# A change to a kernel

A Trainium2 kernel in raw Bass. Each change is traced through the code before it is run; then its result is given, and at the end why.

## The inputs

From the reference program:

~~~python
D_MODEL = 1024
BATCH = 1
SEQ = 256
DEPTH = 2
GRID_W = 64
CTX_LEN = 256
N_MIXERS = 2
N_HEADS = 16
HEAD_DIM = D_MODEL // N_HEADS
NA_KH = 8
NA_KW = 16
NA_QCB = NA_KW
NA_KCB = 2 * NA_KW
WA_KV_HEADS = 4
WA_GROUPS = N_HEADS // WA_KV_HEADS
WA_WINDOW = 128
WA_BLOCK = 128
D_FF = 2816
FFN_RES = 0.5
ROPE_BASE = 10000.0
N_MOD = 9
ALPHA = (2 * DEPTH) ** 0.25
BETA = (8 * DEPTH) ** -0.25
LN_EPS = 1e-5
NEG_INF = -1e30
N_NA_LAYERS = (DEPTH + 1) // 2
N_WA_LAYERS = DEPTH // 2
EPS = 1e-6
FFN_DIM = 1408
Q_BLOCK = 128
SB_HEADS = 4
SB_HEAD_DIM = 64
SB_WIDTH = SB_HEADS * SB_HEAD_DIM
ML_HEADS = 4
ML_HEAD_DIM = 128
ML_WIDTH = ML_HEADS * ML_HEAD_DIM
ML_CHUNK = 128
ML_CONV = 4
ML_FORGET_BIAS_LO = 3.0
ML_FORGET_BIAS_HI = 6.0
MLA_HEADS = 4
MLA_NOPE = 64
MLA_ROPE = 32
MLA_QK = MLA_NOPE + MLA_ROPE
MLA_V = 64
MLA_WIDTH = MLA_HEADS * MLA_V
MLA_Q_RANK = 256
MLA_KV_RANK = 128
ROPE_THETA = 10000.0
N_BRANCH = 3
N_IN = sum(w for _, w in SEGMENTS)
_drawn_inputs = setup_inputs
def setup_inputs(seed=0):
    out = dict(first_inputs(seed))
    for name, value in second_inputs(seed + 1).items():
        if name != "x":
            out[name + "_2"] = value
    return out
def setup_inputs(seed=0):
    import zlib
    import numpy as np
    out = dict(_drawn_inputs(seed))
    spreads = {}
    factors = {'b_mod': 4.81,
     'na_rpb': 8.0,
     'wa_sinks': 8.0,
     'ffn1_norm_2': 4.368,
     'mix_norm_2': 3.165,
     'ml_conv_b_2': 50.69,
     'ml_out_norm_2': 7.252,
     'mla_q_norm_2': 8.0,
     'mla_kv_norm_2': 8.0,
     'mla_q_gain_2': 8.0,
     'mla_k_gain_2': 8.0,
     'ffn2_norm_2': 5.486}
    for name, (base, spread) in spreads.items():
        noise = np.random.default_rng([zlib.crc32(name.encode()), seed]).standard_normal(out[name].shape)
        drawn = base * np.exp(spread * noise) if base else spread * noise
        out[name] = __import__('jax').numpy.asarray(drawn.astype(out[name].dtype))
    for name, factor in factors.items():
        out[name] = (out[name] * factor).astype(out[name].dtype)
    return out
~~~

## The kernel

This version passes the check below. Parts that the changes do not touch are left out, as marked.

~~~python
from contextlib import ExitStack
import numpy as np
import concourse.bass as bass
from concourse import mybir
P = 128
D = 1024
KC = D // P
S = 256
T2 = 2 * S
FF = 2816
HALF = FF // 2
FC = HALF // P
FF2 = 1408
NH = 16
HD = 64
GRID_W = 64
# ... lines 17 to 22 left out
START_CHUNKS = 2 * KC
# ... lines 24 to 26 left out
QK = 96
# ... lines 28 to 38 left out
    def up(self, label=None):
        self.n += 1
        if label is not None:
            self.book[(self.name, label)] = self.n
        return self.sem, 1
    def here(self):
        return self.sem, self.n
    def at(self, *label):
        label = label[0] if len(label) == 1 else label
        if (self.name, label) not in self.book:
            self.book.setdefault("missing", set()).add((self.name, label))
        return self.sem, self.book.get((self.name, label), 1)
def columns(*widths):
    at, out = 0, {}
# ... lines 53 to 58 left out
CONSTW, N_CONSTW = columns(("rope_cos", S), ("rope_sin", S))
# ... lines 60 to 63 left out
VEC2, N_VEC2 = columns(("ffn1_norm", KC), ("mix_norm", KC), ("ffn2_norm", KC), ("b_sbq", 2), ("b_sbk", 2),
                       ("b_mlqk", 8), ("b_mlo", 4), ("b_cq", 2), ("b_ckv", 1), ("b_kr", 1), ("b_gates", 24),
                       ("conv_w", 32), ("conv_b", 8), ("ml_gain", 4), ("q_norm", 2), ("kv_norm", 1),
                       ("q_gain", 1), ("k_gain", 1))
# ... lines 68 to 73 left out
        at, n = cols[name]
# ... lines 75 to 128 left out
    phases = {}
    def ffn(name, arrays, at, halves):
        for half in range(halves):
# ... lines 132 to 152 left out
    for ph in phases.values():
        ph.u0 = u
        u += ph.n
    return phases
def build(nc, A, book):
    phases = plan()
# ... lines 159 to 161 left out
    def sb(name, shape, dt=F32, scope=ctx):
        return scope.enter_context(nc.sbuf_tensor(name, shape, dt))
# ... lines 164 to 167 left out
    banks = ctx.enter_context(nc.psum_tensor("banks", [P, 8, 512], F32))
    raw = [sb(f"raw{i}", [P, FC * 256]) for i in range(2)]
    whi = [sb(f"whi{i}", [P, FC * 256], F32R) for i in range(2)]
    wlo = [sb(f"wlo{i}", [P, FC * 256], F32R) for i in range(2)]
    h = sb("h", [P, KC, T2])
    squares = sb("squares", [P, 2, T2])
    sums = sb("sums", [P, 2, T2])
    scaled = sb("scaled", [P, 2, T2])
    full_u = sb("full_u", [P, 2, T2])
    rstd = sb("rstd", [P, T2])
    var = sums[:, 0]
    k1 = sb("k1", [P, N_CONST1])
    small = sb("small", [P, 160])
    v2 = sb("v2", [P, 2, N_VEC2])
    vX1 = sb("vX1", [P, KC])
    vX0 = sb("vX0", [P, KC])
# ... lines 184 to 190 left out
    vS1 = sb("vS1", [P, 7, KC, 2], scope=block1)
    vS0 = sb("vS0", [P, 7, KC, 2], scope=block1)
# ... lines 193 to 195 left out
    uhi = sb("uhi", [P, KC, T2], F32R, scope=block1)
    ulo = sb("ulo", [P, KC, T2], F32R, scope=block1)
# ... lines 198 to 200 left out
    fhi = sb("fhi", [P, FC, T2], F32R, scope=ffn1_mem)
    flo = sb("flo", [P, FC, T2], F32R, scope=ffn1_mem)
# ... lines 203 to 255 left out
    def c(name):
        table, cols = next((t, n) for t, n in ((k1, CONST1), (window_tables, CONSTW), (k2, CONST2)) if name in n)
        at, n = cols[name]
        return table[:, at:at + n]
    def vec2(l, name, k=0, n=1):
        at = VEC2[name][0] + k
# ... lines 262 to 266 left out
    product = sem("product_done")
    evicted = sem("product_evicted")
# ... lines 269 to 284 left out
    f_silu, f_hi, f_split = sem("ffn_silu_done"), sem("ffn_hidden_hi_done"), sem("ffn_hidden_split_done")
    PE_, ACT_, DVE_, POOL_ = tally("pe_step"), tally("act_step"), tally("dve_step"), tally("pool_step")
    f_scaled, f_full = sem("ffn_gate_scaled"), sem("ffn_hidden_done")
    vec2_loaded = sem("block2_vectors_loaded")
# ... lines 289 to 299 left out
    def split_hi(act, u, it=None, early=False):
        if u >= n_units or (it is None and u in split_early and not early):
            return
        act.wait_ge(landed[u % 2], plus(16 * (u // 2 + 1), 16, it))
        if u >= 2:
            act.wait_ge(product, plus(2 * (u - 1), 4, it))
        act.copy(whi[u % 2][:, 0:unit_size[u]], raw[u % 2][:, 0:unit_size[u]]).then_inc(hi_done, 1)
    def split_lo(dve, u, it=None, early=False):
        if u >= n_units or (it is None and u in split_early and not early):
            return
        n = unit_size[u]
        dve.wait_ge(hi_done, plus(u + 1, 2, it))
        dve.tensor_tensor(wlo[u % 2][:, 0:n], raw[u % 2][:, 0:n], whi[u % 2][:, 0:n].bitcast(F32),
                          ALU.subtract).then_inc(lo_done, 1)
# ... lines 314 to 316 left out
    def split_hi_piece(act, u, piece):
        a = split_piece(u, piece)
        if piece == 0:
            act.wait_ge(landed[u % 2], 16 * (u // 2 + 1))
            act.wait_ge(product, 2 * (u - 1))
        ins = act.copy(whi[u % 2][:, a], raw[u % 2][:, a])
        if piece:
            ins.then_inc(hi_done, 1)
        else:
            ins.then_inc(*ACT_.up(("first half hi", u)))
    def split_lo_piece(dve, u, piece):
        a = split_piece(u, piece)
        if piece:
            dve.wait_ge(hi_done, u + 1)
        else:
            dve.wait_ge(*ACT_.at("first half hi", u))
        ins = dve.tensor_tensor(wlo[u % 2][:, a], raw[u % 2][:, a], whi[u % 2][:, a].bitcast(F32), ALU.subtract)
        if piece:
            ins.then_inc(lo_done, 1)
        else:
            ins.then_inc(*DVE_.up(("first half lo", u)))
    def split_lo_half(dve, u, piece):
        a = split_piece(u, piece)
        dve.wait_ge(hi_done, u + 1)
        ins = dve.tensor_tensor(wlo[u % 2][:, a], raw[u % 2][:, a], whi[u % 2][:, a].bitcast(F32), ALU.subtract)
        if piece:
# ... lines 343 to 350 stand in the diff
        if pairs:
            with e.Fori(0, pairs) as it:
                for j in range(2):
                    one(ph.u0 + first + j, 2 * it + (first + j), it)
        for i in range(first + 2 * pairs, ph.n):
            one(ph.u0 + i, i, None)
    def start_unit(pe, u, it=None, per=2):
        pe.wait_ge(lo_done, plus(u + 1, per, it))
        if u >= 2:
            pe.wait_ge(evicted, plus(u - 1, per, it))
    def bank(u, half):
        return 2 * (u % 2) + half
    def cols(t, u, k, a, b):
        return t[u % 2][:, k * 256 + a:k * 256 + b]
    def feature_major(pe, u, half, chunks, x_hi, x_lo, T, out=None, arrived=None):
        out = banks[:, bank(u, half), 0:T] if out is None else out
        for n, k in enumerate(chunks):
            if arrived is not None:
                pe.wait_ge(*arrived(k))
            w_hi, w_lo = cols(whi, u, k, half * P, half * P + P), cols(wlo, u, k, half * P, half * P + P)
# ... lines 371 to 374 left out
    def chunk_product(pe, u, half, k, x_hi, x_lo, T):
        out = banks[:, bank(u, half), 0:T]
        w_hi, w_lo = cols(whi, u, k, half * P, half * P + P), cols(wlo, u, k, half * P, half * P + P)
# ... lines 378 to 381 left out
    def part_product(pe, u, half, k, x_hi, x_lo, part, start, stop):
        a, b = PARTS[part]
        out = banks[:, bank(u, half), a:b]
        w_hi, w_lo = cols(whi, u, k, half * P, half * P + P), cols(wlo, u, k, half * P, half * P + P)
# ... lines 386 to 398 left out
        for cc in range(4, KC):
# ... lines 400 to 405 left out
        for bank_, summed, last, ready, name in (
                (4 + 2 * part, sums[:, 0, a:b], h[:, KC - 1, a:b], h_ready(s, KC - 1, part), "mean"),
                (5 + 2 * part, sums[:, 1, a:b], squares[:, (KC - 1) % 2, a:b], ACT_.at("sq", s, KC - 1, part), "means")):
# ... lines 409 to 426 left out
    def first_two_units_pe(pe, ph, s):
        u0, u1 = ph.u0, ph.u0 + 1
        first_latents_pe(pe, u0, s)
        start_unit(pe, u1)
        for half in range(2):
            part_unit(pe, u1, half, KC, uhi, ulo, 0)
        for k in range(KC):
            pe.wait_ge(*DVE_.at("u", s, k, 1))
            for half in range(2):
                mm = part_product(pe, u0, half, k, uhi, ulo, 1, k == 0, k == KC - 1)
                if k == KC - 1:
# ... lines 438 to 445 stand in the diff
            for v in (u,):
                for half in range(2):
                    out = banks[:, bank(v, half), 0:T]
                    w_hi, w_lo = (cols(t, v, k, half * P, half * P + P) for t in (whi, wlo))
                    pe.matmul(out, w_hi, x_hi[:, k, 0:T], start=(k == 0), stop=False)
                    pe.matmul(out, w_hi, x_lo[:, k, 0:T], start=False, stop=False)
                    mm = pe.matmul(out, w_lo, x_hi[:, k, 0:T], start=False, stop=(k == KC - 1))
                    if k == KC - 1:
                        mm.then_inc(product, 1)
            if s == 7 and k >= SQUARES_BEHIND:
                square_mean_pe(pe, k - SQUARES_BEHIND)
        if s == 7:
            for k in range(KC - SQUARES_BEHIND, KC):
                square_mean_pe(pe, k)
# ... lines 460 to 470 left out
    MOD_FIRST = {"L0.ffn0.in0": 16, "L0.ffn0.out0": 32, "L0.ffn0.in1": 44, "L0.q": 60, "L0.k": 64, "L0.ffn1.in0": 72,
# ... lines 472 to 474 left out
    def mod_load(pool, n, it=None):
# ... lines 476 to 478 left out
    def mod_loads(pool, name):
        first = MOD_FIRST[name]
        count = 2 * KC if ".in" in name else KC // 2 if name == "L0.q" else 4 * MODS_PER_UNIT[name]
        if first == START_CHUNKS:
            for n in range(first, first + 2):
                mod_load(pool, n)
            first, count = first + 2, count - 2
# ... lines 486 to 488 left out
    def mod_products(dve, n, it=None, source=None, ready=None):
        source_of_start = source is not None
        source = mod_slot[:, n % 2] if source is None else source
        ready = (mod_landed[n % 2], plus(16 * ((n - START_CHUNKS) // 2 + 1), 32, it)) if ready is None else ready
# ... lines 493 to 503 left out
        def chunk(n):
            i = n % START_SLOTS
            if n >= START_SLOTS:
                sp.wait_ge(*PE_.at("scale column", n - START_SLOTS))
            sp.dma_start(scale_start[:, i], A["w_mod_scale"][n]).then_inc(scale_landed[i], 16)
            if n >= START_SLOTS:
                sp.wait_ge(mod_done, 2 * (n - START_SLOTS + 1))
            sp.dma_start(shift_start[:, i], A["w_mod"][n]).then_inc(shift_landed[i], 16)
# ... lines 512 to 543 left out
        def chunk(u, k):
            for half in range(2):
                out = banks[:, bank(u, half), :]
                w_hi, w_lo = (cols(t, u, k, half * P, half * P + P) for t in (whi, wlo))
                pe.matmul(out, w_hi, uhi[:, k, :], start=(k == 0), stop=False)
                pe.matmul(out, w_hi, ulo[:, k, :], start=False, stop=False)
                mm = pe.matmul(out, w_lo, uhi[:, k, :], start=False, stop=(k == KC - 1))
                if k == KC - 1:
                    mm.then_inc(product, 1)
# ... lines 553 to 567 left out
        at = VEC1["b_mod"][0] + n
# ... lines 569 to 602 left out
        first, last = chunks[0] * KC, (chunks[-1] + 1) * KC
        mv = mods[:].rearrange("p l m v -> p (l m) v")[:, first:last]
        at = VEC1["b_mod"][0]
        bias = v1[:, at + first:at + last].rearrange("p (m o) -> p m o", o=1)
# ... lines 607 to 647 left out
        for cc in range(KC):
# ... lines 649 to 656 left out
        for cc in ccs:
# ... lines 658 to 661 left out
    def sums_pool(pool, s, T, source, mean):
        for cc in range(KC - 1):
            if mean:
                pool.wait_ge(*source(cc))
                if cc == 0:
                    pool.tensor_copy(sums[:, 0, 0:T], h[:, 0, 0:T]).then_inc(*POOL_.up(("sum", s, cc)))
                else:
                    pool.wait_ge(*POOL_.at("sum", s, cc - 1))
                    pool.tensor_tensor(sums[:, 0, 0:T], sums[:, 0, 0:T], h[:, cc, 0:T], ALU.add)\
                        .then_inc(*POOL_.up(("sum", s, cc)))
            pool.wait_ge(*ACT_.at("sq", s, cc))
            if cc == 0:
                pool.tensor_copy(sums[:, 1, 0:T], squares[:, 0, 0:T]).then_inc(*POOL_.up(("sq sum", s, cc)))
            else:
# ... lines 676 to 715 stand in the diff
    def layer_input_act(act, s, T, ready, scale, shift, x_hi, src=None):
        for cc in range(KC):
            if ready is not None:
                act.wait_ge(*ready(cc))
            x = h[:, cc] if src is None else src(cc)
            chunk_input_act(act, s, T, cc, scale, shift, x_hi, x)
    def chunk_input_act(act, s, T, cc, scale, shift, x_hi, x):
        for kind, a, b in kinds(T):
            args = dict(scale=scale(cc, kind)) | ({} if shift is None else dict(bias=shift(cc, kind)))
            act.activation(x_hi[:, cc, a:b], x[:, a:b], ACT.Identity, **args)\
                .then_inc(*ACT_.up(("u hi", s, cc)))
        if shift is None:
            return
        if cc >= 2:
            act.wait_ge(*DVE_.at("u", s, cc - 2))
        act.activation(full_u[:, cc % 2, 0:S], x[:, 0:S], ACT.Identity, scale=scale(cc, 0),
                       bias=shift(cc, 0)).then_inc(*ACT_.up(("full", s, cc)))
    def full_ctx_pool(pool, s):
        for cc in range(KC):
# ... lines 735 to 743 left out
    def low_dve(dve, s, T, cc, x_hi, x_lo):
        dve.wait_ge(*ACT_.at("full", s, cc))
        if T == T2:
            dve.wait_ge(*POOL_.at("full", s, cc))
        dve.tensor_tensor(x_lo[:, cc, 0:T], full_u[:, cc % 2, 0:T], x_hi[:, cc, 0:T].bitcast(F32),
                          ALU.subtract).then_inc(*DVE_.up(("u", s, cc)))
# ... lines 750 to 760 left out
        for cc in range(KC):
# ... lines 762 to 768 left out
    def last_evicted(ph):
        return lambda cc: (DVE_.at("half of last unit", ph.u0) if cc == KC - 2 else (evicted, ph.u0 + cc // 2 + 1))
# ... lines 771 to 779 left out
        u, half = out_of(s).u0 + cc // 2, cc % 2
# ... lines 781 to 785 left out
        ins = dve.scalar_tensor_tensor(h[:, cc, a:b], banks[:, bank(u, half), a:b], gated_by(cc, part),
                                       h[:, cc, a:b], ALU.mult, ALU.add)
# ... lines 788 to 797 left out
        dve.tensor_scalar(var[:, a:b], var[:, a:b], 0.0, None, ALU.max).then_inc(*DVE_.up(("var", s, part)))
# ... lines 799 to 815 left out
        u0 = out_of(s).u0
        split_lo(dve, u0 + 3)
        for cc in range(4, KC):
# ... lines 819 to 821 left out
        for cc in range(4):
# ... lines 823 to 827 left out
        for cc in range(2):
# ... lines 829 to 853 left out
        for cc in range(5, KC):
# ... lines 855 to 872 left out
        for cc in ccs:
# ... lines 874 to 927 left out
        u0 = out_of(s).u0
# ... lines 929 to 936 left out
        for cc in (4, 5, 6):
# ... lines 938 to 942 left out
        for cc in range(2):
# ... lines 944 to 948 left out
        for cc in range(3, KC):
# ... lines 950 to 961 left out
        for cc in ccs:
# ... lines 963 to 965 left out
        before = None if cc <= 4 else part
        pool.wait_ge(*h_ready(s, cc, part))
        if cc == 0:
            pool.tensor_copy(sums[:, 0, a:b], h[:, 0, a:b]).then_inc(*POOL_.up(("sum", s, cc, part)))
# ... lines 970 to 987 left out
    def norm_in_parts_pool(pool, s):
        for cc in range(4):
            part_sums_pool(pool, s, cc, None)
        for cc in (4, 5, 6):
            part_sums_pool(pool, s, cc, 0)
        part_sums_pool(pool, s, 4, 1)
        for cc in range(KC):
# ... lines 995 to 999 left out
        for cc in range(KC):
            part_full_pool(pool, s, cc, 1)
        T = T2 if s < 4 else S
        for cc in range(KC):
            for part in range(T // S):
                pool.wait_ge(*ACT_.at("u hi", s, cc, part))
                pool.wait_ge(*POOL_.at("full", s, cc, part))
            pool.tensor_scalar(h[:, cc, 0:T], h[:, cc, 0:T], gA[:, s - 1, cc:cc + 1],
                               bA[:, s - 1, cc:cc + 1], ALU.mult, ALU.add).then_inc(*POOL_.up(("h", s, cc)))
    def scale1(s):
        return lambda cc, kind: vS1[:, s, cc, kind:kind + 1]
# ... lines 1011 to 1038 stand in the diff
        act.activation(u2hi[:, cc, 0:S], h[:, cc, 0:S], ACT.Identity, scale=vec2(l, name, cc))\
            .then_inc(*ACT_.up(("u hi", s, cc)))
    def folded_lo_dve(dve, s, cc):
        l, name = FOLDED[s]
        dve.wait_ge(*ACT_.at("u hi", s, cc))
        dve.scalar_tensor_tensor(u2lo[:, cc, 0:S], h[:, cc, 0:S], vec2(l, name, cc),
                                 u2hi[:, cc, 0:S].bitcast(F32), ALU.mult, ALU.subtract)\
            .then_inc(*DVE_.up(("u", s, cc)))
# ... lines 1047 to 1055 left out
    def first_z_units_pe(pe, l, s):
        u0 = phases[f"M{l}.z"].u0
        for u, x_hi, x_lo, ready in ((u0, yhi, ylo, "first"), (u0 + 1, u2hi, u2lo, "u")):
            start_unit(pe, u)
            for k in range(KC):
                pe.wait_ge(*DVE_.at(ready, s, k))
                for half in range(2):
                    mm = chunk_product(pe, u, half, k, x_hi, x_lo, S)
# ... lines 1064 to 1070 stand in the diff
            dve.wait_ge(product, 2 * u0 + half + 1)
# ... lines 1072 to 1113 stand in the diff
            if cc == 5:
                first_z_dve(dve, l)
            if cc < KC:
                if cc >= 4:
# ... lines 1118 to 1125 left out
        for cc in range(KC):
# ... lines 1127 to 1131 left out
    seen, at = {}, 0
    for name, ph in phases.items():
# ... lines 1134 to 1138 left out
    folded_seen, at = {}, 0
    for name in ("M0.ffn0.in0", "M0.ffn1.in0", "M1.ffn0.in0", "M1.ffn1.in0"):
        folded_seen[name] = at
        at += phases[name].n
    def folded_in_act(act, name, s, buf):
# ... lines 1144 to 1166 stand in the diff
            dve.tensor_tensor(buf["a"][:, u % 2, 0:S], banks[:, bank(u, 0), 0:S], rstd[:, 0:S], ALU.mult)                .then_inc(f_scaled, 1)
            dve.wait_ge(product, plus(2 * u + 2, 4, it))
            dve.tensor_tensor(buf["full"][:, u % 2, 0:S], banks[:, bank(u, 1), 0:S], rstd[:, 0:S], ALU.mult)                .then_inc(evicted, 1)
            if u == ph.u0 and s != 7:
                split_lo(dve, u + 2)
            dve.wait_ge(evicted, plus(u + 1, 2, it))
            dve.wait_ge(f_silu, plus(f + 1, 2, it))
            dve.tensor_tensor(buf["full"][:, u % 2, 0:S], buf["a"][:, u % 2, 0:S], buf["full"][:, u % 2, 0:S],
                              ALU.mult).then_inc(f_full, 1)
            if it is not None or ph.u0 < u < ph.u0 + ph.n - 1:
                split_lo(dve, u + 2, it)
# ... lines 1178 to 1204 stand in the diff
            if u >= 2:
                act.wait_ge(evicted, plus(u - 1, 2, it))
            act.activation(buf["a"][:, u % 2, 0:T], banks[:, bank(u, 0), 0:T], ACT.Silu).then_inc(f_silu, 1)
            if T == S and (it is not None or u + 1 < ph.u0 + ph.n):
# ... lines 1209 to 1219 stand in the diff
            dve.wait_ge(f_silu, plus(f + 1, 2, it))
            if f >= 2:
                dve.wait_ge(f_split, plus(f - 1, 2, it))
            dve.tensor_tensor(buf["full"][:, u % 2, 0:T], buf["a"][:, u % 2, 0:T], banks[:, bank(u, 1), 0:T],
# ... lines 1224 to 1226 left out
            dve.wait_ge(f_hi, plus(f + 1, 2, it))
            dve.tensor_tensor(buf["lo"][:, i, 0:T], buf["full"][:, u % 2, 0:T],
                              buf["hi"][:, i, 0:T].bitcast(F32), ALU.subtract).then_inc(f_split, 1)
# ... lines 1230 to 1236 stand in the diff
        for i in range(ph.n if s is None else 2):
            start_unit(pe, ph.u0 + i)
            for half in range(2):
# ... lines 1240 to 1244 left out
    def out_pe(pe, name, T, x_hi, x_lo, arrived, s=None):
        ph = phases[name]
# ... lines 1247 to 1259 left out
    def out_act(act, name, s=None, T=None):
        ph = phases[name]
        if name not in ("M0.wo", "M1.wo"):
            split_hi(act, ph.u0 + 1)
        for i in range(ph.n):
# ... lines 1265 to 1268 left out
            if s in FOLDED or s in FIRST_FOLDED:
# ... lines 1270 to 1277 left out
                if i == ph.n - 1 and s in FIRST_FOLDED:
                    split_hi_piece(act, TAKES[s].u0 + 1, 0)
                    split_hi_piece(act, TAKES[s].u0 + 1, 1)
                elif i == ph.n - 1:
# ... lines 1282 to 1296 stand in the diff
            u = ph.u0 + i
            if i or name not in ("M0.wo", "M1.wo"):
                split_lo(dve, u + 1)
# ... lines 1300 to 1305 stand in the diff
                if ready is not None:
                    dve.wait_ge(*ready(cc))
                for kind, a, b in kinds(T):
                    ins = dve.scalar_tensor_tensor(h[:, cc, a:b], banks[:, bank(u, half), a:b], gated_by(cc, kind),
# ... lines 1310 to 1333 left out
    def gate1(s):
        return lambda cc, kind: vG[:, s, cc, kind:kind + 1]
    def block1_ffn(engine, e, tag, s, T):
        after = dict(s=s + 1, T=T)
        if engine == "pe":
# ... lines 1339 to 1346 stand in the diff
                if half and T == T2:
                    norm_in_parts_act(e, s + 1)
                else:
                    out_act(e, f"{tag}.out{half}", **(after if half else {}))
        if engine == "dve":
            for half in range(2):
# ... lines 1353 to 1359 stand in the diff
                    mod_loads(e, f"{tag}.{part}")
            if T == T2:
                if s == 3:
# ... lines 1363 to 1396 left out
                    p0, a = tile["at"]
# ... lines 1398 to 1486 left out
                dve.tensor_tensor(y_lo[:, t["chunk"], 0:w], banks[:, 6 + t["group"] % 2, 0:w],
                                  y_hi[:, t["chunk"], 0:w].bitcast(F32), ALU.subtract)\
# ... lines 1489 to 1504 left out
                    tiles[-1]["added ready"] = POOL_.at("bias", hd, t) if t < 2 else None
# ... lines 1506 to 1525 left out
        for what, T in (("q", Tq), ("k", T2)):
# ... lines 1527 to 1545 left out
        ph = phases[f"{tag}.v"]
# ... lines 1547 to 1574 left out
        for what, T, dst, scale in (("q", Tq, qT, -HD ** -0.5), ("k", T2, kT, 1.0)):
# ... lines 1576 to 1591 left out
        ph = phases[f"{tag}.v"]
# ... lines 1593 to 1628 left out
        ph = phases[f"{tag}.v"]
# ... lines 1630 to 1669 left out
                    pool.tensor_tensor(bias, mask, bias, ALU.subtract).then_inc(*POOL_.up(("bias", 2 * ck + side, t)))
# ... lines 1671 to 1682 left out
    LF, CUM, FTOT, R_, M_, RMAX, NEGM, EXPARG, EXPS, DEN, RDEN, SS, MNEW, ABS = 0, 1, 2, 3, 4, 5, 6, 7, 9, 11, 13, 14, 15, 16
# ... lines 1684 to 1741 left out
        act.activation(e, e, ACT.Exp, scale=-1.0).then_inc(*ACT_.up())
        act.wait_ge(*ACT_.here())
        act.activation(e, e, ACT.Ln, bias=c("one")).then_inc(*ACT_.up(("sb ln", l, r)))
# ... lines 1745 to 1847 left out
        act.activation(ab, ab, ACT.Exp, scale=-1.0).then_inc(*ACT_.up())
        act.wait_ge(*ACT_.here())
        act.activation(ab, ab, ACT.Ln, bias=c("one")).then_inc(*ACT_.up(("ml ln", l)))
# ... lines 1851 to 2598 left out
    def _(pe):
# ... lines 2600 to 2605 left out
        block1_ffn("pe", pe, "L0.ffn1", 2, T2)
        block1_ffn("pe", pe, "L1.ffn0", 3, T2)
        qkv_pe(pe, "L1", 4, S)
# ... lines 2609 to 2615 stand in the diff
            ffn_in_pe(pe, f"M{l}.ffn0.in0", s, S, u2hi, u2lo)
            ffn_out_pe(pe, f"M{l}.ffn0.out0", S, NARROW)
            mix_pe(pe, l, s + 1)
# ... lines 2619 to 2653 left out
    def _(dve):
        start_dve(dve)
        block1_ffn("dve", dve, "L0.ffn0", 0, T2)
        qkv_dve(dve, "L0")
        attention_dve(dve, "L0", na_steps(), uhi, ulo)
        out_dve(dve, "L0.wo", T2, gate1(1), lambda cc: POOL_.at("h", 1, cc), 2)
        block1_ffn("dve", dve, "L0.ffn1", 2, T2)
# ... lines 2661 to 2667 stand in the diff
        for l in range(2):
            s = 7 + 3 * l
            half_gate = lambda cc, kind: 0.5
            folded_in_dve(dve, f"M{l}.ffn0.in0", s, NARROW)
# ... lines 2672 to 2795 left out
~~~

## The check

Each version is built for the chip and then run in the instruction-level simulator with its race detector on. The run must end, and the outputs must be finite and agree with the reference within bounds. A version can fail by a data race, a semaphore race, a deadlock, NaN or inf, wrong values, a read of memory that it has not written, or a refusal by the build. The simulator fills memory that was never written with NaN and refuses most reads of bytes that still belong to an earlier tile.

## Change 1, to the kernel above

~~~diff
--- before.py
+++ after.py
@@ -343,8 +343,8 @@
             ins.then_inc(lo_done, 1)
         else:
             ins.then_inc(*DVE_.up(("first half lo", u)))
-    def sweep(e, ph, one, tail=0):
-        first = min(2, ph.n)
+    def sweep(e, ph, one, tail=0, first=2):
+        first = min(first, ph.n)
         for i in range(first):
             one(ph.u0 + i, i, None)
         pairs = (ph.n - first - 1 - tail) // 2 if ph.n >= 8 else 0
@@ -438,8 +438,27 @@
                     mm.then_inc(product, 1)
         for half in range(2):
             part_unit(pe, u1, half, KC, uhi, ulo, 1).then_inc(product, 1)
-    def first_unit(pe, ph, s, x_hi, x_lo, T):
-        u = ph.u0
+    PLAIN_UNITS = 3
+    def plain_units_pe(pe, ph, s):
+        x_hi, x_lo = plain_tiles(s)
+        for u in range(ph.u0, ph.u0 + PLAIN_UNITS):
+            start_unit(pe, u)
+            for k in range(KC):
+                if u == ph.u0:
+                    pe.wait_ge(*DVE_.at("plain", s, k))
+                for half in range(2):
+                    out = banks[:, bank(u, half), 0:S + 2]
+                    w_hi, w_lo = (cols(t, u, k, half * P, half * P + P) for t in (whi, wlo))
+                    pe.matmul(out, w_hi, x_hi[:, k, 0:S + 2], start=(k == 0), stop=False)
+                    pe.matmul(out, w_hi, x_lo[:, k, 0:S + 2], start=False, stop=False)
+                    mm = pe.matmul(out, w_lo, x_hi[:, k, 0:S + 2], start=False, stop=(k == KC - 1))
+                    if k == KC - 1:
+                        mm.then_inc(product, 1)
+                if u == ph.u0 and k == (2 if s == 5 else 1):
+                    mean_pe(pe, s, S, last_evicted(BEFORE_CENTRED[s]))
+                if u == ph.u0 and k == (4 if s == 5 else 3):
+                    means_pe(pe, s, S)
+    def first_unit(pe, ph, s, x_hi, x_lo, T, u):
         start_unit(pe, u)
         for k in range(KC):
             pe.wait_ge(*DVE_.at("u", s, k))
@@ -676,40 +695,134 @@
                 pool.wait_ge(*POOL_.at("sq sum", s, cc - 1))
                 pool.tensor_tensor(sums[:, 1, 0:T], sums[:, 1, 0:T], squares[:, cc % 2, 0:T], ALU.add)\
                     .then_inc(*POOL_.up(("sq sum", s, cc)))
-    def means_pe(pe, s, T, source):
-        def mean_of(bank_, summed, x, ready):
-            pe.matmul(banks[:, bank_, 0:T], c("mean1024"), summed, start=True, stop=False)
-            pe.wait_ge(*ready)
-            return pe.matmul(banks[:, bank_, 0:T], c("mean1024"), x, start=False, stop=True)
-        if source is not None:
-            pe.wait_ge(*POOL_.at("sum", s, KC - 2))
-            mean_of(4, sums[:, 0, 0:T], h[:, KC - 1, 0:T], source(KC - 1)).then_inc(*PE_.up(("mean", s)))
+    def mean_of(pe, bank_, summed, x, ready, T):
+        pe.matmul(banks[:, bank_, 0:T], c("mean1024"), summed, start=True, stop=False)
+        pe.wait_ge(*ready)
+        return pe.matmul(banks[:, bank_, 0:T], c("mean1024"), x, start=False, stop=True)
+    def mean_pe(pe, s, T, source):
+        pe.wait_ge(*POOL_.at("sum", s, KC - 2))
+        mean_of(pe, 4, sums[:, 0, 0:T], h[:, KC - 1, 0:T], source(KC - 1), T).then_inc(*PE_.up(("mean", s)))
+    def means_pe(pe, s, T):
         pe.wait_ge(*POOL_.at("sq sum", s, KC - 2))
-        mean_of(5, sums[:, 1, 0:T], squares[:, (KC - 1) % 2, 0:T], ACT_.at("sq", s, KC - 1))\
+        mean_of(pe, 5, sums[:, 1, 0:T], squares[:, (KC - 1) % 2, 0:T], ACT_.at("sq", s, KC - 1), T)\
             .then_inc(*PE_.up(("means", s)))
     TAKES = {s: ph for s, ph in zip([x for x in range(6)] + list(range(7, 13)), after_norm)}
     CENTRED = {5: TAKES[5], 6: TAKES[7]}
+    BEFORE_CENTRED = {5: phases["L1.wo"], 6: phases["L1.ffn1.out1"]}
+    PLAIN_OF = {"L1.ffn1.in0": 5, "M0.ffn0.in0": 6}
+    def rstd_of(s, T):
+        return rstd[:, S:T2] if s == 6 else rstd[:, 0:T]
+    def plain_tiles(s):
+        return (fhi[:, FC - KC:FC], flo[:, FC - KC:FC]) if s == 5 else (uhi, ulo)
+    def plain_vectors(s):
+        return (vS1[:, s, :, 0], vS0[:, s, :, 0]) if s == 5 else (vX1[:], vX0[:])
+    def plain_result(s, j, half):
+        u = CENTRED[s].u0 + j
+        at = slice((j // 2) * S, (j // 2 + 1) * S)
+        if s == 6:
+            return (scaled, full_u)[half][:, j % 2, at]
+        if half == 0:
+            return scaled[:, u % 2, at]
+        return full_u[:, u % 2, S:T2] if j < 2 else squares[:, 0, 0:S]
+    plain_mean = sums[:, 1, S:T2]
+    def plain_shift(j):
+        return small[:, 4 * j + 2:4 * j + 4]
+    def plain_columns_dve(dve, s):
+        x_hi, x_lo = plain_tiles(s)
+        if s == 6:
+            l, name = FOLDED[s + 1]
+            at = VEC2[name][0]
+            gain = v2[:, l, at:at + KC]
+            dve.wait_ge(vec2_loaded, 16)
+            dve.tensor_tensor(vX1[:], vS1[:, s, :, 0], gain, ALU.mult).then_inc(*DVE_.up())
+            dve.tensor_tensor(vX0[:], vS0[:, s, :, 0], gain, ALU.mult).then_inc(*DVE_.up())
+            dve.wait_ge(*DVE_.here())
+        for i, vector in enumerate(plain_vectors(s)):
+            dve.tensor_copy(x_hi[:, :, S + i], vector).then_inc(*DVE_.up())
+        dve.wait_ge(*DVE_.here())
+        for i, vector in enumerate(plain_vectors(s)):
+            dve.tensor_tensor(x_lo[:, :, S + i], vector, x_hi[:, :, S + i].bitcast(F32), ALU.subtract)\
+                .then_inc(*DVE_.up(("plain columns", s)))
+    def plain_hi_act(act, s, cc):
+        act.wait_ge(*DVE_.at("plain columns", s))
+        act.wait_ge(*last_evicted(BEFORE_CENTRED[s])(cc))
+        act.activation(plain_tiles(s)[0][:, cc, 0:S], h[:, cc, 0:S], ACT.Identity,
+                       scale=plain_vectors(s)[0][:, cc:cc + 1]).then_inc(*ACT_.up(("plain hi", s, cc)))
+    def plain_lo_dve(dve, s, cc):
+        x_hi, x_lo = plain_tiles(s)
+        dve.wait_ge(*ACT_.at("plain hi", s, cc))
+        dve.scalar_tensor_tensor(x_lo[:, cc, 0:S], h[:, cc, 0:S], plain_vectors(s)[0][:, cc:cc + 1],
+                                 x_hi[:, cc, 0:S].bitcast(F32), ALU.mult, ALU.subtract)\
+            .then_inc(*DVE_.up(("plain", s, cc)))
+    def plain_evict_dve(dve, s, j):
+        u = CENTRED[s].u0 + j
+        b = bank(u, 0)
+        gain, shift = small[:, 4 * j:4 * j + 2], plain_shift(j)
+        dve.wait_ge(product, 2 * u + 2)
+        dve.tensor_scalar(gain, banks[:, b:b + 2, S], -1.0, None, ALU.mult).then_inc(*DVE_.up())
+        dve.tensor_copy(shift, banks[:, b:b + 2, S + 1]).then_inc(*DVE_.up())
+        dve.wait_ge(*DVE_.here())
+        dve.wait_ge(*ACT_.at("mean copy", s))
+        for half in range(2):
+            ins = dve.scalar_tensor_tensor(plain_result(s, j, half), plain_mean, gain[:, half:half + 1],
+                                           banks[:, b + half, 0:S], ALU.mult, ALU.add)
+            if half:
+                ins.then_inc(evicted, 1)
+            else:
+                ins.then_inc(*DVE_.up())
+        dve.wait_ge(*DVE_.here())
+        dve.wait_ge(evicted, u + 1)
+        for half in range(2):
+            x = plain_result(s, j, half)
+            dve.tensor_tensor(x, x, rstd_of(s, S), ALU.mult).then_inc(*DVE_.up(("plain out", s, j)))
     def rstd_act(act, s, T, mean):
         if mean:
             act.wait_ge(*PE_.at("mean", s))
             act.activation(var[:, 0:T], banks[:, 4, 0:T], ACT.Square).then_inc(*ACT_.up(("mean2", s)))
-            split_hi_piece(act, CENTRED[s].u0 + 1, 1)
+            act.copy(plain_mean, banks[:, 4, 0:T]).then_inc(*ACT_.up(("mean copy", s)))
             act.wait_ge(*DVE_.at("var", s))
             act.activation(var[:, 0:T], var[:, 0:T], ACT.Ln, bias=c("ln_eps")).then_inc(*ACT_.up())
         else:
             act.wait_ge(*PE_.at("means", s))
             act.activation(var[:, 0:T], banks[:, 5, 0:T], ACT.Ln, bias=c("rms_eps")).then_inc(*ACT_.up())
         act.wait_ge(*ACT_.here())
-        act.activation(rstd[:, 0:T], var[:, 0:T], ACT.Exp, scale=-0.5).then_inc(*ACT_.up(("rstd", s)))
+        act.activation(rstd_of(s, T), var[:, 0:T], ACT.Exp, scale=-0.5).then_inc(*ACT_.up(("rstd", s)))
     CENTRED_EARLY = 4
     def centre_dve(dve, s, T):
+        u = CENTRED[s].u0 + 1
+        plain_lo_dve(dve, s, KC - 2)
+        split_lo_piece(dve, u, 0)
+        plain_lo_dve(dve, s, KC - 1)
+        dve.wait_ge(*PE_.at("mean", s))
+        for cc in range(CENTRED_EARLY):
+            centre_chunk(dve, s, T, cc)
+        split_lo_piece(dve, u, 1)
         dve.wait_ge(*ACT_.at("mean2", s))
         dve.wait_ge(*PE_.at("means", s))
         dve.tensor_tensor(var[:, 0:T], banks[:, 5, 0:T], var[:, 0:T], ALU.subtract).then_inc(*DVE_.up())
         dve.wait_ge(*DVE_.here())
         dve.tensor_scalar(var[:, 0:T], var[:, 0:T], 0.0, None, ALU.max).then_inc(*DVE_.up(("var", s)))
-        for cc in range(CENTRED_EARLY):
+        for cc in range(CENTRED_EARLY, KC):
             centre_chunk(dve, s, T, cc)
+        dve.wait_ge(*ACT_.at("rstd", s))
+    def scale_chunk(dve, s, T, cc):
+        dve.wait_ge(*DVE_.at("centred", s, cc))
+        dve.tensor_tensor(h[:, cc, 0:T], h[:, cc, 0:T], rstd_of(s, T), ALU.mult).then_inc(*DVE_.up(("n", s, cc)))
+    def normed_chunks_dve(dve, s, T, chunk):
+        u0 = CENTRED[s].u0
+        scale_chunk(dve, s, T, 0)
+        scale_chunk(dve, s, T, 1)
+        plain_evict_dve(dve, s, 0)
+        split_lo(dve, u0 + 2)
+        for cc in range(KC):
+            if cc == 2:
+                plain_evict_dve(dve, s, 1)
+                split_lo(dve, u0 + 3)
+            chunk(cc)
+            if cc + 2 < KC:
+                scale_chunk(dve, s, T, cc + 2)
+        plain_evict_dve(dve, s, 2)
+        split_lo(dve, u0 + 4)
     def centre_chunk(dve, s, T, cc):
         dve.tensor_tensor(h[:, cc, 0:T], h[:, cc, 0:T], banks[:, 4, 0:T], ALU.subtract)\
             .then_inc(*DVE_.up(("centred", s, cc)))
@@ -1011,28 +1124,18 @@
     def shift1(s):
         return lambda cc, kind: vS0[:, s, cc, kind:kind + 1]
     def norm1_dve(dve, s, T):
-        split_lo_piece(dve, CENTRED[s].u0 + 1, 0)
         centre_dve(dve, s, T)
-        dve.wait_ge(*ACT_.at("rstd", s))
-        for cc in range(KC + 1):
-            if cc < KC:
-                dve.wait_ge(*DVE_.at("centred", s, cc))
-                dve.tensor_tensor(h[:, cc, 0:T], h[:, cc, 0:T], rstd[:, 0:T], ALU.mult)\
-                    .then_inc(*DVE_.up(("n", s, cc)))
-            if cc < KC - CENTRED_EARLY:
-                centre_chunk(dve, s, T, cc + CENTRED_EARLY)
-            if cc and s < 6:
-                low_dve(dve, s, T, cc - 1, uhi, ulo)
-        split_lo_piece(dve, CENTRED[s].u0 + 1, 1)
+        normed_chunks_dve(dve, s, T, lambda cc: low_dve(dve, s, T, cc, uhi, ulo))
     def norm1_act(act, s, T):
+        u0 = CENTRED[s].u0
         rstd_act(act, s, T, True)
-        if s < 6:
-            layer_input_act(act, s, T, lambda cc: DVE_.at("n", s, cc), scale1(s), shift1(s), uhi)
-            return
+        split_hi(act, u0 + 2)
         for cc in range(KC):
             act.wait_ge(*DVE_.at("n", s, cc))
-            act.activation(h[:, cc, 0:T], h[:, cc, 0:T], ACT.Identity, scale=vS1[:, s, cc, 0:1],
-                           bias=vS0[:, s, cc, 0:1]).then_inc(*ACT_.up(("h", s, cc)))
+            chunk_input_act(act, s, T, cc, scale1(s), shift1(s), uhi, h[:, cc])
+            if cc == 1:
+                split_hi(act, u0 + 3)
+        split_hi(act, u0 + 4)
     FOLDED = {7: (0, "ffn1_norm"), 9: (0, "ffn2_norm"), 10: (1, "ffn1_norm"), 12: (1, "ffn2_norm")}
     def folded_hi_act(act, s, cc):
         l, name = FOLDED[s]
@@ -1064,7 +1167,7 @@
                     if k == KC - 1:
                         mm.then_inc(product, 1)
                 if ready == "first" and k == 3:
-                    means_pe(pe, s, S, None)
+                    means_pe(pe, s, S)
     def first_z_dve(dve, l):
         u0 = phases[f"M{l}.z"].u0
         for half in range(2):
@@ -1072,42 +1175,29 @@
             dve.tensor_tensor(sbq[:, half], banks[:, bank(u0, half), 0:S], rstd[:, 0:S], ALU.mult)\
                 .then_inc(*DVE_.up(("sbq scaled", l, half)))
     def last_norm1_dve(dve, s):
-        l, name = FOLDED[s + 1]
-        at = VEC2[name][0]
-        gain = v2[:, l, at:at + KC]
-        dve.wait_ge(vec2_loaded, 16)
-        dve.tensor_tensor(vX1[:], vS1[:, s, :, 0], gain, ALU.mult).then_inc(*DVE_.up())
-        dve.tensor_tensor(vX0[:], vS0[:, s, :, 0], gain, ALU.mult).then_inc(*DVE_.up(("vX", s)))
-        split_lo_piece(dve, CENTRED[s].u0 + 1, 0)
+        def chunk(k):
+            dve.wait_ge(*ACT_.at("u hi", s + 1, k))
+            dve.tensor_scalar(h[:, k, 0:S], h[:, k, 0:S], vS1[:, s, k, 0:1], vS0[:, s, k, 0:1],
+                              ALU.mult, ALU.add).then_inc(*DVE_.up(("h", s, k)))
+            dve.wait_ge(*DVE_.at("h", s, k))
+            folded_lo_dve(dve, s + 1, k)
         centre_dve(dve, s, S)
-        dve.wait_ge(*ACT_.at("rstd", s))
-        for cc in range(KC + 1):
-            if cc < KC:
-                dve.wait_ge(*DVE_.at("centred", s, cc))
-                dve.tensor_tensor(h[:, cc, 0:S], h[:, cc, 0:S], rstd[:, 0:S], ALU.mult)\
-                    .then_inc(*DVE_.up(("n", s, cc)))
-            if cc < KC - CENTRED_EARLY:
-                centre_chunk(dve, s, S, cc + CENTRED_EARLY)
-            if cc:
-                k = cc - 1
-                dve.wait_ge(*ACT_.at("u hi", s + 1, k))
-                dve.tensor_scalar(h[:, k, 0:S], h[:, k, 0:S], vS1[:, s, k, 0:1], vS0[:, s, k, 0:1],
-                                  ALU.mult, ALU.add).then_inc(*DVE_.up(("h", s, k)))
-                dve.wait_ge(*DVE_.at("h", s, k))
-                folded_lo_dve(dve, s + 1, k)
-        split_lo_piece(dve, CENTRED[s].u0 + 1, 1)
+        normed_chunks_dve(dve, s, S, chunk)
     SQUARES_BEHIND = 2
     def last_norm1_act(act, s):
+        u0 = CENTRED[s].u0
         rstd_act(act, s, S, True)
-        act.wait_ge(*DVE_.at("vX", s))
+        split_hi(act, u0 + 2)
         for cc in range(KC):
             act.wait_ge(*DVE_.at("n", s, cc))
             act.activation(u2hi[:, cc, 0:S], h[:, cc, 0:S], ACT.Identity, scale=vX1[:, cc:cc + 1],
                            bias=vX0[:, cc:cc + 1]).then_inc(*ACT_.up(("u hi", s + 1, cc)))
+            if cc == 1:
+                split_hi(act, u0 + 3)
             if cc >= SQUARES_BEHIND:
                 squares_act(act, s + 1, S, lambda k: DVE_.at("h", s, k), (cc - SQUARES_BEHIND,))
+        split_hi(act, u0 + 4)
         squares_act(act, s + 1, S, lambda k: DVE_.at("h", s, k), range(KC - SQUARES_BEHIND, KC))
-        split_hi(act, TAKES[s + 1].u0 + 2)
     def norm2_dve(dve, s, l, name, x_hi, x_lo):
         dve.wait_ge(*ACT_.at("rstd", s))
         for cc in range(KC + 1):
@@ -1144,23 +1234,40 @@
         ph = phases[name]
         def one(u, i, it):
             f, g = seen[name] + u - ph.u0, folded_seen[name] + u - ph.u0
+            plain = s == 7 and it is None and u < ph.u0 + PLAIN_UNITS
             if u == ph.u0 and s != 7:
                 split_hi(act, u + 2)
             act.wait_ge(f_scaled, plus(g + 1, 2, it))
             act.activation(buf["a"][:, u % 2, 0:S], buf["a"][:, u % 2, 0:S], ACT.Silu).then_inc(f_silu, 1)
-            if it is not None or ph.u0 < u < ph.u0 + ph.n - 1:
+            if not plain and (it is not None or ph.u0 < u < ph.u0 + ph.n - 1):
                 split_hi(act, u + 2, it)
             act.wait_ge(f_full, plus(g + 1, 2, it))
             act.copy(buf["hi"][:, i, 0:S], buf["full"][:, u % 2, 0:S]).then_inc(f_hi, 1)
-        sweep(act, ph, one, 2)
+        sweep(act, ph, one, 2, PLAIN_UNITS if s == 7 else 2)
     def folded_in_dve(dve, name, s, buf):
         ph = phases[name]
         def one(u, i, it):
             f, g = seen[name] + u - ph.u0, folded_seen[name] + u - ph.u0
+            plain = s == 7 and it is None and u < ph.u0 + PLAIN_UNITS
             if u == ph.u0:
-                if s == 7:
-                    split_lo(dve, u + 2)
                 dve.wait_ge(*ACT_.at("rstd", s))
+            if plain:
+                j = u - ph.u0
+                if f >= 2:
+                    dve.wait_ge(f_split, f - 1)
+                dve.wait_ge(*DVE_.at("plain out", s - 1, j))
+                dve.scalar_tensor_tensor(buf["a"][:, u % 2, 0:S], plain_result(s - 1, j, 0), plain_shift(j)[:, 0:1],
+                                         rstd[:, 0:S], ALU.add, ALU.mult).then_inc(f_scaled, 1)
+                dve.scalar_tensor_tensor(buf["full"][:, u % 2, 0:S], plain_result(s - 1, j, 1), plain_shift(j)[:, 1:2],
+                                         rstd[:, 0:S], ALU.add, ALU.mult).then_inc(*DVE_.up(("plain up", s - 1, j)))
+                dve.wait_ge(*DVE_.at("plain up", s - 1, j))
+                dve.wait_ge(f_silu, f + 1)
+                dve.tensor_tensor(buf["full"][:, u % 2, 0:S], buf["a"][:, u % 2, 0:S], buf["full"][:, u % 2, 0:S],
+                                  ALU.mult).then_inc(f_full, 1)
+                dve.wait_ge(f_hi, f + 1)
+                dve.tensor_tensor(buf["lo"][:, i, 0:S], buf["full"][:, u % 2, 0:S],
+                                  buf["hi"][:, i, 0:S].bitcast(F32), ALU.subtract).then_inc(f_split, 1)
+                return
             dve.wait_ge(product, plus(2 * u + 1, 4, it))
             if f >= 2:
                 dve.wait_ge(f_split, plus(f - 1, 2, it))
@@ -1178,27 +1285,42 @@
             dve.wait_ge(f_hi, plus(f + 1, 2, it))
             dve.tensor_tensor(buf["lo"][:, i, 0:S], buf["full"][:, u % 2, 0:S],
                               buf["hi"][:, i, 0:S].bitcast(F32), ALU.subtract).then_inc(f_split, 1)
-        sweep(dve, ph, one, 2)
+        sweep(dve, ph, one, 2, PLAIN_UNITS if s == 7 else 2)
     def ffn_in_pe(pe, name, s, T, x_hi, x_lo):
         ph = phases[name]
+        plain = PLAIN_OF.get(name)
         def one(u, i, it):
             if T == T2 and ph in after_norm and u <= ph.u0 + 1:
                 if u == ph.u0 and s:
                     first_two_units_pe(pe, ph, s)
                 return
+            if plain is not None and it is None and u <= ph.u0 + PLAIN_UNITS:
+                if u == ph.u0:
+                    plain_units_pe(pe, ph, plain)
+                if u == ph.u0 + PLAIN_UNITS:
+                    first_unit(pe, ph, s, x_hi, x_lo, T, u)
+                return
             if ph in after_norm and u == ph.u0:
-                first_unit(pe, ph, s, x_hi, x_lo, T)
-                if s in FOLDED and s != 7:
-                    means_pe(pe, s, S, None)
+                first_unit(pe, ph, s, x_hi, x_lo, T, u)
+                means_pe(pe, s, S)
                 return
             start_unit(pe, u, it)
             for half in range(2):
                 feature_major(pe, u, half, range(KC), x_hi, x_lo, T).then_inc(product, 1)
-        sweep(pe, ph, one)
+        sweep(pe, ph, one, 0, 2 if plain is None else PLAIN_UNITS + 1)
     def ffn_in_act(act, name, T, buf):
         ph = phases[name]
+        plain = PLAIN_OF.get(name)
         def one(u, i, it):
             f = seen[name] + u - ph.u0
+            if plain is not None and it is None and u < ph.u0 + PLAIN_UNITS:
+                j = u - ph.u0
+                act.wait_ge(*DVE_.at("plain out", plain, j))
+                act.activation(buf["a"][:, u % 2, 0:T], plain_result(plain, j, 0), ACT.Silu,
+                               bias=plain_shift(j)[:, 0:1]).then_inc(f_silu, 1)
+                act.wait_ge(*DVE_.at("plain full", plain, j))
+                act.copy(buf["hi"][:, i, 0:T], buf["full"][:, u % 2, 0:T]).then_inc(f_hi, 1)
+                return
             if T == T2 or u == ph.u0:
                 split_hi(act, u + 1, it)
             act.wait_ge(product, plus(2 * u + 1, 4, it))
@@ -1209,11 +1331,24 @@
                 split_hi(act, u + 2, it)
             act.wait_ge(evicted, plus(u + 1, 2, it))
             act.copy(buf["hi"][:, i, 0:T], buf["full"][:, u % 2, 0:T]).then_inc(f_hi, 1)
-        sweep(act, ph, one, 2 if T == S else 0)
+        sweep(act, ph, one, 2 if T == S else 0, 2 if plain is None else PLAIN_UNITS)
     def ffn_in_dve(dve, name, T, buf):
         ph = phases[name]
+        plain = PLAIN_OF.get(name)
         def one(u, i, it):
             f = seen[name] + u - ph.u0
+            if plain is not None and it is None and u < ph.u0 + PLAIN_UNITS:
+                j = u - ph.u0
+                if f >= 2:
+                    dve.wait_ge(f_split, f - 1)
+                dve.wait_ge(f_silu, f + 1)
+                dve.scalar_tensor_tensor(buf["full"][:, u % 2, 0:T], plain_result(plain, j, 1), plain_shift(j)[:, 1:2],
+                                         buf["a"][:, u % 2, 0:T], ALU.add, ALU.mult)\
+                    .then_inc(*DVE_.up(("plain full", plain, j)))
+                dve.wait_ge(f_hi, f + 1)
+                dve.tensor_tensor(buf["lo"][:, i, 0:T], buf["full"][:, u % 2, 0:T],
+                                  buf["hi"][:, i, 0:T].bitcast(F32), ALU.subtract).then_inc(f_split, 1)
+                return
             if (T == T2 or u == ph.u0) and (u > ph.u0 or name != "L0.ffn0.in1"):
                 split_lo(dve, u + 1, it)
             dve.wait_ge(product, plus(2 * u + 2, 4, it))
@@ -1230,7 +1365,7 @@
             if it is not None and name in MOD_FIRST:
                 for n in range(2):
                     mod_products(dve, MOD_FIRST[name] + 2 * ((u - ph.u0) % 2) + n, it)
-        sweep(dve, ph, one, 2 if T == S else 0)
+        sweep(dve, ph, one, 2 if T == S else 0, 2 if plain is None else PLAIN_UNITS)
         vectors_after(dve, name)
     def ffn_out_pe(pe, name, T, buf, s=None):
         ph, before = phases[name], seen[name.replace("out", "in")]
@@ -1282,15 +1417,17 @@
                     split_hi(act, TAKES[s].u0 + 1, early=True)
                 continue
             if i < ph.n - 1:
+                for cc in (2 * i, 2 * i + 1):
+                    plain_hi_act(act, s, cc)
                 squares_act(act, s, T, last_evicted(ph), (2 * i, 2 * i + 1))
                 continue
             act.preload_act_table_set("natural_log_exp_and_others")
+            plain_hi_act(act, s, KC - 2)
             squares_act(act, s, T, last_evicted(ph), (KC - 2,))
-            if s in CENTRED:
-                split_hi_piece(act, CENTRED[s].u0 + 1, 0)
-            else:
-                split_hi(act, TAKES[s].u0 + 1, early=True)
+            split_hi_piece(act, CENTRED[s].u0 + 1, 0)
+            plain_hi_act(act, s, KC - 1)
             squares_act(act, s, T, last_evicted(ph), (KC - 1,))
+            split_hi_piece(act, CENTRED[s].u0 + 1, 1)
     def out_dve(dve, name, T, gated_by, ready, s=None):
         ph = phases[name]
         for i in range(2 if s in (1, 2, 3, 4) else ph.n):
@@ -1300,6 +1437,11 @@
             if (s in FOLDED or s in FIRST_FOLDED) and i:
                 for cc in (2 * i - 2, 2 * i - 1):
                     folded_lo_dve(dve, s, cc) if s in FOLDED else first_lo_dve(dve, s, cc)
+            if s in CENTRED and i == 1:
+                plain_columns_dve(dve, s)
+            if s in CENTRED and i:
+                for cc in (2 * i - 2, 2 * i - 1):
+                    plain_lo_dve(dve, s, cc)
             for half in range(2):
                 cc = 2 * i + half
                 dve.wait_ge(product, 2 * u + half + 1)
@@ -1339,8 +1481,6 @@
             for half in range(2):
                 ffn_in_pe(e, f"{tag}.in{half}", s, T, uhi, ulo)
                 ffn_out_pe(e, f"{tag}.out{half}", T, WIDE, s + 1 if half and T == T2 else None)
-            if T == S:
-                means_pe(e, s + 1, T, last_evicted(phases[f"{tag}.out1"]))
         if engine == "act":
             for half in range(2):
                 ffn_in_act(e, f"{tag}.in{half}", T, WIDE)
@@ -1353,7 +1493,7 @@
                 ffn_in_dve(e, f"{tag}.in{half}", T, WIDE)
                 out_dve(e, f"{tag}.out{half}", T, gate1(s),
                         last_evicted(phases[f"{tag}.out0"]) if half else lambda cc: POOL_.at("h", s, cc),
-                        s + 1 if half and T == T2 else None)
+                        s + 1 if half else None)
         if engine == "pool":
             for part in ("in0", "out0", "in1"):
                 if f"{tag}.{part}" in MOD_FIRST:
@@ -2609,7 +2749,6 @@
         qkv_done(pe, "L1")
         attention_pe(pe, "L1", wa_steps())
         out_pe(pe, "L1.wo", S, uhi, ulo, lambda k: DVE_.at("L1", "out", k))
-        means_pe(pe, 5, S, last_evicted(phases["L1.wo"]))
         block1_ffn("pe", pe, "L1.ffn1", 5, S)
         for l in range(2):
             s = 7 + 3 * l
@@ -2661,7 +2800,7 @@
         block1_ffn("dve", dve, "L1.ffn0", 3, T2)
         qkv_dve(dve, "L1")
         attention_dve(dve, "L1", wa_steps(), uhi, ulo)
-        out_dve(dve, "L1.wo", S, gate1(4), lambda cc: POOL_.at("h", 4, cc))
+        out_dve(dve, "L1.wo", S, gate1(4), lambda cc: POOL_.at("h", 4, cc), 5)
         norm1_dve(dve, 5, S)
         block1_ffn("dve", dve, "L1.ffn1", 5, S)
         last_norm1_dve(dve, 6)
~~~

### Trace

1. Hunks in order.
- `sweep`: new `first` argument.
- `plain_units_pe` is new: banks `bank(u,half)` at width S+2 = 258, mean banks 4 and 5, `product`. `first_unit` takes `u`.
- `means_pe` is split. New `plain_*` helpers use fhi/flo[3:11] (s=5), uhi/ulo (s=6), `scaled`, `full_u`, `squares[:,0]`, `small[0:12]` and `sums[:,1,S:T2]`. `rstd_of(6)` moves to `rstd[:,S:T2]`. `centre_dve` is reordered.
- `norm1_*` and `last_norm1_*` are rebuilt; the vX products move to `plain_columns_dve`.
- `folded_in_*` and `ffn_in_*` get plain branches for three units.
- `out_act` and `out_dve` emit the plain hi/lo inputs, and two `means_pe` calls are removed.

2. Loop indices. FC = 11, so an in-phase has n = 11 if one unit fills one `buf["hi"][:, i]`.
- PE, first=4, tail=0: pairs = (11-4-1)//2 = 3, loop units 4..9, tail unit 10.
- ACT/DVE, first=3, tail=2: pairs = (11-3-1-2)//2 = 2, loop units 3..6, static units 7..10.
- Each `u` passed is the unit of trip 0, so `u % 2` holds on every trip.

3. Are the splits issued once each, in order? For s=5, `out_act` gives u0+1 in two pieces. `norm1_act` gives u0+2, u0+3 and u0+4. The loop at u0+3 gives `u + 2` = u0+5. DVE mirrors this: pieces in `centre_dve`, three in `normed_chunks_dve`, then the loop. For s=7 `not plain` suppresses j=1,2 and unit 3 splits u0+5. `hi_done` and `lo_done` stay consecutive, provided `split_early` (left out) does not hold u0+2..u0+4.

4. `evicted` and `product`. `plain_units_pe` gives 2 `product` increments per unit, at k=7. `plain_evict_dve` gives one `evicted` per unit and waits for `u + 1`. The plain branches return before their own `evicted`, so the totals match. `f_silu`, `f_hi` and `f_split` each get one increment per unit, and in `folded_in_*` so do `f_scaled` and `f_full`.

5. Is there a wait cycle?
- PE unit u0 at k needs "plain" k. Chunks 0..5 come in `out_dve`, and 6, 7 open `centre_dve`.
- `mean_pe` needs POOL sum 6 and `evicted`. `means_pe` needs ACT sq 7, issued in `out_act`.
- ACT's piece 1 waits only in piece 0, for `product >= 2*u0`.
- `split_hi(u0+2)` waits for `product >= 2(u0+1)`, unit u0, which needs no rstd.
- At cc=1, `split_hi(u0+3)` needs unit u0+1, which needs `lo_done` from piece 1 in `centre_dve`, already issued.
- Unit u0+2 needs `evicted >= u0+1` and `split_lo(u0+2)`, both before chunk 0.
- `split_hi(u0+4)` needs unit u0+2 only. `plain_evict_dve(2)` follows `chunk(7)`.
- For s=6, ACT squares(0) at cc=2 needs "h" 0 from `chunk(0)`. DVE at cc=2 needs hi u0+3, which ACT issued at cc=1. n(2) and n(3) come after chunks 0 and 1.
No cycle forms.

6. Is h overwritten before its readers finish? Centring waits for "mean" only, which covers the POOL sums and evict 7. The ACT reads of chunks 0..3 are plain hi and squares. DVE waited for "plain hi" 7, a later ACT tally than sq 0..6. Chunk 7 is centred after "mean2", which ACT issues after sq 7. The DVE reads in `plain_lo_dve` 0..5 precede "plain" 7 with no DVE self-wait. This is a write after a read on one in-order engine, and it is weighed in step 11.

7. Are banks 4 and 5 shared between engines? Before the change, `centre_dve` waited for `ACT_.at("mean2", s)` before any `centre_chunk`, so ACT's read of bank 4 had finished. Now both engines start on the same event:
- ACT: `act.wait_ge(*PE_.at("mean", s))`, then `activation(var, banks[:, 4, 0:T], ACT.Square)`, then `act.copy(plain_mean, banks[:, 4, 0:T])`.
- DVE: `dve.wait_ge(*PE_.at("mean", s))`, then four `centre_chunk` calls, each reading `banks[:, 4, 0:T]`.
Between the wait on "mean" and chunks 0..3, DVE waits on nothing from ACT. Its "mean2" wait now comes after those chunks. ACT's two reads wait on nothing from DVE.

8. Does read against read matter? The Trainium skill, "PSUM — Partial Sum Buffer", states that two engines on one bank and quadrant at once raise the collision error, reads against reads included. It measured this for a ScalarE read paired with a VectorE read, and colliding readers mostly get wrong data. Both accesses here cover all 128 partitions of bank 4, columns 0:256. The later chunks 4..7 wait for "mean2" but not "mean copy", so the ACT copy of bank 4 is also unordered against them. "mean copy" is first awaited in `plain_evict_dve`, after all centring. The conflict first arises at s=5, in `norm1_dve(dve, 5, S)`. It follows from the printed waits, on any schedule.

9. `plain_mean = sums[:,1,S:T2]`. POOL at T=S writes only 0:S, so the two are disjoint. It is written by "mean copy" and read after that wait. For s=6 it is rewritten long after DVE's "var" and "n" chains of s=5. `var` is `sums[:,0]`, written after "mean", which follows PE's read of it.

10. Result buffers.
- s=5, half 1: j<2 uses `full_u[:, u%2, S:T2]`, while `chunk_input_act` uses 0:S. j=2 uses `squares[:,0,0:S]`, last read by POOL sq sum 6, which "means" covers.
- s=5, half 0: j=0 and j=2 share a parity but use columns 0:S and S:T2.
- s=6: the three regions per tile are distinct by `j % 2` and `at`.
- Columns S and S+1 of the inputs are written at i=1, before any "plain hi", which waits for "plain columns".
- fhi[3:11] is overwritten at i=3 only after `product` for unit 3.
- uhi/ulo for s=6 were last read by L1.ffn1.in1, which finished before out1.
- `folded_in_dve` reads `rstd[:,0:S]` after "rstd" 7, apart from `rstd[:,S:T2]`.
- In `ffn_in_dve`, `plain_result(j,1)` is read without its own wait. ACT's Silu waited for "plain out", whose label holds the count of half 1, and `f_silu` carries that order over.
- Where `buf["a"]`, `buf["full"]` and the other users of `small` lie is left out.

11. Operands. Each `scalar_tensor_tensor` has one PSUM tensor input and an SBUF pointer scalar. 258 fp32 fit one 512-column bank. Banks b and b+1 are read after `product >= 2u+2`. No SBUF is added. The F32R column copies and the width of 258 meet no printed builder check, and the Trainium skill does not say more on them. The same-engine overwrite of step 6 is partly closed by the "mean" wait, whose PE position k=2 follows "plain" 0..2 only; chunk 3 rests on queue order.

12. Weighing. Counts, cycles and first writes close on printed lines. What stays open is bank 4, read by ACT (Square, copy) and DVE (`centre_chunk`) with no semaphore between them, met first at s=5. A refusal of the new F32R operands would come earlier but nothing printed shows one. The forecast is a PSUM bank conflict on bank 4.

Verdict before the run: it fails with a data race (chance of passing: 35 in 100).

### Result

The version failed with a data race.

~~~text
PsumBankConflict: PSUM bank conflict (core 0): Activation READ(banks) and the earlier DVE READ(banks) both use PSUM bank 4, partitions 0-31, and nothing orders them: the earlier instruction is DVE instruction #1334 and engine Activation is only synchronized with DVE instructions through #1327.
Prior Instruction I-21637 : DVE TensorTensor out=[dt.float32@h_set+1536:[[4096, 128], [1, 256]]] in=[dt.float32@h_set+1536:[[4096, 128], [1, 256]], dt.float32@banks_set+2048:[[4096, 128], [1, 256]]] op=AluOpType.subtract  update:S[dve_step]++1
Current Instruction I-16931 : ACT Activation wait:S[pe_step]>=275 out=[dt.float32@sums_set:[[1024, 128], [1, 256]]] in=[dt.float32@banks_set+2048:[[4096, 128], [1, 256]], 0, 1, 0] func=ActivationFunctionType.Square  update:S[act_step]++1
~~~

## Trying a fix

Step 7 found it: DVE #1334 is the `centre_chunk` read of bank 4, ACT's Square, knowing DVE only through #1327, the other. Of one repair place on each engine, a DVE wait for "mean copy" covers Square, copy and all eight chunks, while ACT's chain up to "mean copy" stays free of centring.

~~~diff
--- before.py
+++ after.py
@@ -795,4 +795,5 @@
         plain_lo_dve(dve, s, KC - 1)
         dve.wait_ge(*PE_.at("mean", s))
+        dve.wait_ge(*ACT_.at("mean copy", s))
         for cc in range(CENTRED_EARLY):
             centre_chunk(dve, s, T, cc)
~~~

ACT reaches "mean copy" after its two weight pieces, square 7 and "mean", none of which needs centring, so the new wait closes no cycle, and no count changes. Both sites, s=5 and s=6, go through `centre_dve`. The risk is a fault that the first one hid: overlap of `uhi` with `u2hi`, of the plain results with the narrow buffers, or of `small` with other users, all placed in left-out lines. Passing is somewhat likelier than not. Chance of passing: 62 in 100.

The patched version passed the check.

The run confirms that the new wait clears the bank 4 conflict and that no forecast hidden fault shows; the passing version was not run on a chip. The patch cures the fault but gives up the overlap of early centring with ACT's two reads, and piece 1 of DVE's weight split now follows that wait. `split_lo_piece(dve, u, 1)` could stand before it. The forecast's buffer risks were guesses at left-out lines.

## Why change 1 failed

The deciding rule is in the Trainium skill, "PSUM — Partial Sum Buffer": two engines may not use one bank and quadrant at once, reads included.

Before the change, `dve.wait_ge(*ACT_.at("mean2", s))` stood before every `centre_chunk`, and ACT's only read of bank 4 came before that signal.

A chip would be harmed when the reads overlap: that page reports status 1004 and mostly wrong data for colliding readers (not run for this kernel).

The trace in hindsight. Steps 7 and 8 decided it.

Step 6 stands: `out_act` issues "plain hi" 7 after sq 0..6, and chunk 7 is centred after "mean2", which follows sq 7. Step 11 is false in "chunk 3 rests on queue order". Before centring, DVE waits for "plain hi" 6, which waited for DVE's "half of last unit", and `mean_pe` waits for `evicted` of the last out unit; `out_dve` issues both evictions after `plain_lo_dve` 0..5. Its PE position "k=2" holds at s=5 only; at s=6 `mean_pe` is called at k=1. Step 11 also overstates "Each `scalar_tensor_tensor` has one PSUM tensor input": among the new ones only those in `plain_evict_dve` read PSUM. None of these errors touched the forecast.

Steps 2, 3 and 10 rested on left-out lines (phase size, `split_early`, `buf`). The runs show that the build accepts width 258 and the F32R column copies. The patched version keeps the chunk 3 overwrite of step 11, which those waits order.

To carry over. When a wait is moved from a consumer's signal to the producer's signal, list every engine that now starts on that event and check whether two of them touch the same PSUM bank and quadrant; two reads by different engines also need a semaphore order, direct or through other waits.
